# Two-layer transformer trunk with gated linear attention, attention and feed-forward blocks

A Trainium2 kernel in Tile, and a series of changes to it. Each change is traced through the code, then its result is given.

The kernel runs two layers over 256 tokens of width 1024, held as two halves of 128 tokens in `h`. Weights stream from HBM in the order of `plan`: each unit outside the pairs is loaded into a `raw` tile and split by ScalarE and VectorE into a high and a low part in `wh` and `wl` tiles (four slots each), and TensorE forms each product from three matmuls (`mm3`). Activations are normalised, transposed through PSUM and split into the `big` tiles of a `Split` such as `uT`; PSUM results share the eight `acc` slots. Side work sits in generator tasks that `tick()` advances after groups of matmuls, so the point at which a task emits its instructions is counted in ticks. Semaphores are drawn from the order in which the code writes and reads each tile, and `on` also keeps the start-up instructions of one engine in emission order.

## The inputs

The reference program's inputs, by name, type and shape:

~~~text
x: float32 [1, 256, 1024]
p: float32 [2, 1, 256, 256]
g_mix_pre: float32 [2, 1024]
w_in: float32 [2, 1024, 6688]
w_alpha_up: float32 [2, 2, 16, 512]
b_alpha: float32 [2, 2, 512]
g_gla_out: float32 [2, 256]
g_q_norm: float32 [2, 128]
g_k_norm: float32 [2, 128]
w_o_gla: float32 [2, 1024, 1024]
w_o_attn: float32 [2, 1024, 1024]
w_out: float32 [2, 1024, 1024]
g_mix_post: float32 [2, 1024]
g_ffn_pre: float32 [2, 1024]
w_ffn_in: float32 [2, 1024, 5632]
w_ffn_out: float32 [2, 2816, 1024]
g_ffn_post: float32 [2, 1024]
w_ple_proj: float32 [2, 256, 1024]
w_ple_gate: float32 [2, 1024, 1024]
g_ple_post: float32 [2, 1024]
~~~

## The kernel

This version passes the check below. Parts that the changes do not touch are left out, as marked.

~~~python
import math
from contextlib import ExitStack, nullcontext
from itertools import chain
import concourse.bass as bass
import concourse.tile as tile
from concourse import mybir
from concourse._compat import with_exitstack
from concourse.masks import make_identity
F32 = mybir.dt.float32
F32R = mybir.dt.float32r
BF16 = mybir.dt.bfloat16
AF = mybir.ActivationFunctionType
ALU = mybir.AluOpType
AX = mybir.AxisListType
P = 128
T = 256
D = 1024
DEPTH = 2
EPS = 1e-6
SCRATCH = 1024
AHEAD, EMPTY, EMPTY_FIRST = 400, 100, 1600
WAIT, WAIT_FIRST, WAIT_NEXT, WAIT_H, WAIT_FFN, WAIT_MIX = 6, 4, 9, 5, 4, 3
W = dict(r=5, z=6, s0=4, s=3, s1=9, o0=1, o=1, k=4, q=3, a0=1, a1=4, a2=4, a3=1, g=6)
STEPS_FIRST = "00 10 01 11 02 12 03 13".split()
STEPS = "00 01 02 10 03 11 12 13".split()
HIDDEN = 2816
NBLK = HIDDEN // 256
FFN = "uu12u34u5u67" "uo12o34o5o67" "poo12o345o67"
PLAIN, PAIRS = (4, 5, 10), (2, 6, 8)
OUT = (0, 1, 2, 3, 4, 5, 10, 6, 7, 8, 9)
WAIT_PAIR, WAIT_LAST = 9, (3, 4)
UNIT = 2112
RQ = ((0, 288), (288, 672), (672, 1056))
C_GQ, C_GK, C_GV, C_GG, C_RA = 0, 512, 1024, 2048, 3072
C_AQ, C_AK, C_GA, C_GB = 3104, 4128, 4640, 5664
@with_exitstack
def trunk_kernel(ctx: ExitStack, tc: tile.TileContext, a: dict, out: bass.AP):
    nc = tc.nc
    PSUM = bass.MemoryType.PSUM
    cp = ctx.enter_context(tc.tile_pool(name="cp", bufs=1))
    rawp = ctx.enter_context(tc.tile_pool(name="rawp", bufs=2))
    wp = ctx.enter_context(tc.tile_pool(name="wp", bufs=4))
    bigp = ctx.enter_context(tc.tile_pool(name="bigp", bufs=9))
    b4p = ctx.enter_context(tc.tile_pool(name="b4p", bufs=10))
    smp = ctx.enter_context(tc.tile_pool(name="smp", bufs=4))
    accp = ctx.enter_context(tc.tile_pool(name="accp", bufs=8, space=PSUM))
    uid = [0]
    part = ["start"]
    def nm(s):
        uid[0] += 1
        return f"{s}_{part[0]}_{uid[0]}"
    def big(dt=F32):
        return bigp.tile([P, 2048], dt, tag="big", name=nm("big"))
    def mid(dt=F32):
        return b4p.tile([P, 1024], dt, tag="mid", name=nm("mid"))
    def acc():
        return accp.tile([P, 512], F32, tag="acc", name=nm("acc"))
    def aux():
        return accp.tile([P, 512], F32, tag="acc", name=nm("aux"))
    def t512():
        return smp.tile([P, 512], F32, tag="t512", name=nm("t512"), bufs=5)
    def small(n, tag, bufs=None):
        return smp.tile([P, n], F32, tag=tag, name=nm(tag), **({"bufs": bufs} if bufs else {}))
    def mm(o, lhsT, rhs, start, stop):
        return nc.tensor.matmul(o, lhsT, rhs, start=start, stop=stop)
    def mm3(o, l, r, start, stop):
        (lh, ll), (rh, rl) = l, r
        mm(o, lh, rh, start, False)
        mm(o, lh, rl, False, False)
        mm(o, ll, rh, False, stop)
    def vmul(out, in0, in1):
        nc.vector.tensor_tensor(out=out, in0=in0, in1=in1, op=ALU.mult)
    def vsub(out, in0, in1):
        nc.vector.tensor_tensor(out=out, in0=in0, in1=in1, op=ALU.subtract)
    def split(hi, lo, src):
        nc.scalar.copy(hi, src)
        vsub(lo, src, hi.bitcast(F32))
    h = cp.tile([P, 2, D], F32, tag="h", name="h")
    line = {}
    def on(e, f, *args, **kw):
        with tc.issue_after(line[e].ins) if e in line else nullcontext():
            line[e] = f(*args, **kw)
    keep = cp.tile([P, 512], BF16, tag="keep", name="keep")
    on("dve", nc.vector.memset, keep, 1.0)
    on("dve", nc.vector.memset, keep.rearrange("p (c t) -> p c t", t=P)[:, :, 0:1], 0.0)
    gmix = mid()
    def load_gain(c0, c1):
        on("dma", nc.sync.dma_start, gmix[:, c0:c1], a["g_mix_pre"][0, c0:c1].unsqueeze(0).broadcast_to([P, c1 - c0]))
    def load_x(hf):
        for j in range(2):
            c = slice(j * 512, (j + 1) * 512)
            on("dma", nc.sync.dma_start, h[:, hf, c], a["x"][0, hf * P : (hf + 1) * P, c])
    ident = cp.tile([P, P], F32, tag="ident", name="ident")
    make_identity(nc, ident)
    neghalf = cp.tile([P, 8], F32, tag="neghalf", name="neghalf")
    nc.gpsimd.memset(neghalf, -0.5)
    def unit(w, kh, c0):
        return lambda t: [
            (
                t[:, :2048].rearrange("p (k c) -> p k c", c=512),
                w[kh * 512 : (kh + 1) * 512, c0 : c0 + 512].rearrange("(k p) c -> p k c", p=P),
            )
        ]
    def unit_gate_up(w, kh, b):
        return lambda t: [
            (
                t[:, :2048].rearrange("p (k c) -> p k c", c=512)[:, :, s * 256 : (s + 1) * 256],
                w[kh * 512 : (kh + 1) * 512, s * HIDDEN + b * 256 : s * HIDDEN + (b + 1) * 256].rearrange(
                    "(k p) c -> p k c", p=P
                ),
            )
            for s in range(2)
        ]
    def unit_rows(w, n, c0=0, c1=D, parts=1):
        if parts == 2:
            return lambda t: [
                (t[:, k * (c1 - c0) : (k + 1) * (c1 - c0)], w[(2 * n + k) * P : (2 * n + k + 1) * P, c0:c1])
                for k in range(2)
            ]
        return lambda t: [
            (
                t[:, : 2 * (c1 - c0)].rearrange("p (k c) -> p k c", k=2),
                w[n * 256 : (n + 1) * 256, c0:c1].rearrange("(k p) c -> p k c", p=P),
            )
        ]
    plan = []
    for l in range(DEPTH):
        w = a["w_in"][l]
        plan += [unit_rows(w, n, C_RA, C_RA + 1056, 2 if l + n == 0 else 1) for n in range(4)]
        for c0 in (C_AK, C_GQ, C_GK, C_GV, C_GV + 512, C_GG, C_GG + 512, C_GA, C_GA + 512, C_GB, C_GB + 512):
            plan += [unit(w, kh, c0) for kh in range(2)]
        for j in range(2):
            for wo in (a["w_o_gla"][l], a["w_o_attn"][l]):
                plan += [unit(wo, kh, j * 512) for kh in range(2)]
        plan += [unit(a["w_out"][l], kh, j * 512) for kh in range(2) for j in range(2)]
        w = a["w_ffn_in"][l]
        blocks = [[unit_gate_up(w, kh, b) for kh in range(2)] for b in range(NBLK)]
        plan += blocks[0] + blocks[1]
        plains = [u for b in PLAIN for u in blocks[b]]
        pairs = [[unit(w, kh, c + b * 256) for kh in range(2) for c in (0, HIDDEN)] for b in PAIRS]
        outs = [unit_rows(a["w_ffn_out"][l], n) for n in OUT]
        for x in FFN.replace("p", ""):
            if x == "1":
                pair = pairs.pop(0)
            plan.append(plains.pop(0) if x == "u" else outs.pop(0) if x == "o" else (pair, int(x)))
        plan += outs
        plan += [unit_rows(a["w_ple_proj"][l], 0)]
        plan += [unit(a["w_ple_gate"][l], kh, j * 512) for kh in range(2) for j in range(2)]
    class Load:
        def __init__(self, make, own=None, waits=False):
            self.make, self.own, self.waits, self.raw, self.n = make, own, waits, None, 0
        def start(self):
            if self.own:
                self.raw = self.own()
            else:
                self.raw = rawp.tile([P, UNIT], F32, tag="raw", name=nm("raw"))
            return self.make(self.raw)
    class Stream:
        def __init__(self, depth):
            self.depth, self.held, self.room, self.ready, self.open = depth, 0, 0, [], False
            self.loads, self.jobs, self.lend = [], [], False
            pairs = {}
            for item in plan:
                if callable(item):
                    x = Load(item)
                    self.loads.append(x)
                    self.jobs.append(lambda x=x: self.plain(x))
                else:
                    units, n = item
                    if n == 1:
                        b11, b12, b21, b22 = units
                        x, z = (Load(b, lambda tag=tag: self.lent(tag), tag == "wh") for b, tag in ((b11, "wh"), (b12, "wl")))
                        y, q = Load(b22, big), Load(b21)
                        pairs[id(units)] = x, y, z, q
                        self.loads += [x, y, z]
                    if n == 5:
                        self.loads.append(q)
                    self.jobs.append(lambda p=pairs[id(units)], n=n: self.step(n, *p))
        def lent(self, tag):
            if tag == "wh":
                self.held += 1
                self.lend = False
            return wp.tile([P, UNIT], F32R, tag=tag, name=nm("lent")).bitcast(F32)
        def load(self, between=lambda: None):
            self.room += 1
            self.start(between)
        def start(self, between=lambda: None):
            while self.loads and (self.lend or not self.loads[0].waits) and (self.loads[0].own or self.room):
                x = self.loads.pop(0)
                self.room -= not x.own
                moves = x.start()
                for dst, src in moves:
                    if self.open:
                        nc.sync.dma_start(dst, src)
                    else:
                        on("dma", nc.sync.dma_start, dst, src)
                    between()
                x.n = sum(math.prod(dst.shape[1:]) for dst, _ in moves)
        def put(self, x, parts=2):
            wh = wp.tile([P, UNIT], F32R, tag="wh", name=nm("wh"))
            wl = wp.tile([P, UNIT], F32R, tag="wl", name=nm("wl"))
            self.ready.append((wh, wl))
            self.held += 1
            cuts = [slice(j * x.n // parts, (j + 1) * x.n // parts) for j in range(parts)]
            return [(wh[:, c], wl[:, c], x.raw[:, c]) for c in cuts]
        def pieces(self):
            return self.jobs.pop(0)()
        def plain(self, x):
            return self.put(x)
        def made(self, x):
            for piece in self.put(x):
                split(*piece)
# ... lines 213 to 235 left out
        def fill(self):
            while self.open and self.held < self.depth and self.jobs:
                pieces = self.jobs.pop(0)()
                for piece in pieces or ():
                    split(*piece)
                if pieces:
                    self.load()
        def take(self):
            self.fill()
            return self.ready.pop(0)
        def done(self, n=1):
            self.held -= n
            self.start()
            self.fill()
    ws = Stream(4)
    def gain(v, t, n):
        nc.sync.dma_start(t[:, :n], v.unsqueeze(0).broadcast_to([P, n]))
        return t[:, :n]
    class Task:
        def __init__(self, gen, name, group=None):
            self.gen, self.name, self.left, self.over, self.group = gen, name, 0, False, group
            tasks.append(self)
            self.go()
        def go(self):
            kept, part[0] = part[0], self.name
            self.left = next(self.gen, None)
            part[0] = kept
            if self.left is None:
                self.over = True
                tasks.remove(self)
        def need(self):
            while not self.over:
                self.go()
    tasks = []
    def tick():
        for t in list(tasks):
            t.left -= 1
            if t.left <= 0:
                t.go()
    class Split:
        def __init__(self):
            self.t = {}
            self.makers = {0: [], 1: []}
        def at(self, k, n, t0, tn):
            if k // 4 not in self.t:
                self.t[k // 4] = big(F32R).rearrange("p (k s t) -> p k s t", s=2, t=T)
            t = self.t[k // 4]
            return [t[:, k % 4 : k % 4 + n, s, t0 : t0 + tn] for s in range(2)]
        def need(self, hf, k=None):
            kept = []
            for t in self.makers[hf]:
                if k is None or t.group in (None, k // 4):
                    t.need()
                else:
                    kept.append(t)
            self.makers[hf] = kept
        def put(self, src, k, n, t0, tn):
            split(*self.at(k, n, t0, tn), src.rearrange("p (k t) -> p k t", t=tn))
        def tok(self, k, hf):
            return [t[:, 0, :] for t in self.at(k, 1, hf * P, P)]
        def all(self, k):
            return [t[:, 0, :] for t in self.at(k, 1, 0, T)]
    def transpose_in(sp, src, k, n, hf, plain=None):
        ps = aux()
        for i in range(n):
            nc.tensor.transpose(ps[:, i * P : (i + 1) * P], src[:, i * P : (i + 1) * P], ident)
        with tc.high_priority(AHEAD):
            sp.put(ps[:, : n * P], k, n, hf * P, P)
        if plain is not None:
            nc.scalar.copy(plain, ps[:, : n * P])
    last_pow = [None]
    def in_turn():
        return tc.issue_after(last_pow[0].ins) if last_pow[0] is not None else nullcontext()
    def inv_sqrt(t, n, mul, add):
        with in_turn():
            nc.gpsimd.tensor_scalar(out=t, in0=t, scalar1=mul, scalar2=add, op0=ALU.mult, op1=ALU.add)
        last_pow[0] = nc.gpsimd.tensor_tensor(out=t, in0=t, in1=neghalf[:, :n], op=ALU.pow)
# ... lines 313 to 337 left out
    def scale_gain(out, in0, r, g):
        nc.vector.scalar_tensor_tensor(out=out, in0=in0, scalar=r, in1=g, op0=ALU.mult, op1=ALU.mult)
    def halves(t):
        return [t[:, j * 512 : (j + 1) * 512] for j in range(2)]
    def turn_in(sp, x, hf, wait, plain=None):
        def turn():
            yield wait
            for j, y in enumerate(halves(x)):
                transpose_in(sp, y, 4 * j, 4, hf, plain and plain[j])
        sp.makers[hf].append(Task(turn(), part[0]))
    def pre_norm(g, hf, sp, wait=WAIT, plain=None):
        x, gs = halves(h[:, hf, :]), halves(g)
        with tc.high_priority(AHEAD):
            xn = mid()
            r = row_rstd(x)
            for j, y in enumerate(halves(xn)):
                scale_gain(y, x[j], r, gs[j])
        turn_in(sp, xn, hf, wait, plain)
    def post_norm_add(parts, g, hf, behind=None, store=None):
        with tc.high_priority(AHEAD):
            yt = mid()
            r = row_rstd(parts, behind)
            cuts, c = [], 0
            for src in parts:
                cuts.append(slice(c, c + src.shape[-1]))
                c += src.shape[-1]
            for j, (src, c) in enumerate(zip(parts, cuts)):
                with tc.issue_after(last_square[0].ins) if j and len(parts) == 3 and behind is not None else nullcontext():
                    vmul(yt[:, c], src, g[:, c])
            for c in cuts if store else (slice(0, 512), slice(512, 1024)):
                x = h[:, hf, c]
                nc.vector.scalar_tensor_tensor(out=x, in0=yt[:, c], scalar=r, in1=x, op0=ALU.mult, op1=ALU.add)
                if store:
                    store(c)
    def amode(o, sp, hf, k0, w, first, last, c0=0):
        wh, wl = (t[:, :2048].rearrange("p (k c) -> p k c", c=512)[:, :, c0 : c0 + o.shape[-1]] for t in w)
        sp.need(hf, k0)
        for k in range(4):
            mm3(o, sp.tok(k0 + k, hf), (wh[:, k, :], wl[:, k, :]), first and k == 0, last and k == 3)
            if k % 2 and (k == 3 or o.shape[-1] == 512):
                tick()
    def wmode(os_, sp, k0, w, first, last):
        wh, wl = (t[:, :2048].rearrange("p (k c) -> p k c", c=512) for t in w)
        for hf in range(2):
            sp.need(hf, k0)
        for f in range(4):
            o = os_[f // 2][:, (f % 2) * T : (f % 2 + 1) * T]
            s = slice(f * P, (f + 1) * P)
            for k in range(4):
                mm3(
                    o, (wh[:, k, s], wl[:, k, s]), sp.all(k0 + k),
                    first and k == 0 and f % 2 == 0, last and k == 3 and f % 2 == 1,
                )
            tick()
    def times(o, act, first=True):
        wh, wl = (t[:, :2048].rearrange("p (k c) -> p k c", c=512) for t in ws.take())
        for k in range(4):
            (ah, al), h, lo = act(k), wh[:, k, :], wl[:, k, :]
            for n, (x, y) in enumerate(((ah, h), (ah, lo), (al, h))):
                nc.tensor.matmul(
                    o, x, y, start=first and k + n == 0, stop=k == 3 and n == 2, skip_group_check=not first
                )
            if k % 2:
                tick()
        ws.done()
    def sums(x):
        made = []
        def make():
            yield 1
            (a11, a12), (a21, a22) = x
            s2 = t512()
            vsub(a22, a21, a22)
            vsub(s2, a11, a22)
            vsub(a12, a12, s2)
            yield 1
            vsub(a21, a21, a11)
            for s in (a12, a22, a21, s2):
                parts = halves(mid(F32R))
                split(*parts, s)
                made.append([p.rearrange("p (k t) -> p k t", t=P) for p in parts])
                yield 1
        return made, Task(make(), part[0])
    def seven(sp, forms, gated):
        made, task = forms
        quad = lambda hf, j: lambda k: sp.tok(4 * j + k, hf)
        form = lambda i: lambda k: [p[:, k, :] for p in made[i]]
        def add(out, x, y):
            nc.vector.tensor_tensor(out=out, in0=x, in1=y, op=ALU.add)
        (p1, v), (p3, p7) = (halves(mid()) for _ in range(2))
        c11 = acc()
        times(c11, quad(0, 0))
        nc.scalar.copy(p1, c11)
        yield
        task.need()
        o = acc()
        times(o, form(0))
        nc.scalar.copy(p3, o)
        yield
        p5 = acc()
        times(p5, form(1))
        yield
        o = acc()
        times(o, form(2))
        nc.scalar.copy(p7, o)
        yield
        o = acc()
        times(o, form(3))
        vsub(v, o, p1)
# ... lines 446 to 457 left out
    def project_t(sp):
        o = [acc(), acc()]
        for kh in range(2):
            wmode(o, sp, kh * 4, ws.take(), kh == 0, kh == 1)
            ws.done()
        return o
    def project(sp):
        o = [acc(), acc()]
        for kh in range(2):
            w = ws.take()
            for hf in range(2):
                amode(o[hf], sp, hf, kh * 4, w, kh == 0, kh == 1)
            ws.done()
        return o
    def by_half(sp, then):
        us = {}
        for hf in range(2):
            o = [acc(), acc()]
            if hf == 1:
                o = [o[0], o[1][:, 0:256], acc()[:, 0:256]]
            for kh in range(2):
                for j in range(2):
                    if hf == 0:
                        us[kh, j] = ws.take()
                for j, t in enumerate(o):
                    amode(t, sp, hf, kh * 4, us[kh, min(j, 1)], kh == 0, kh == 1, 256 * (j == 2))
                    if hf == 1 and j != 1:
                        ws.done()
            then(hf, o)
    def rope_tables(l):
        ropes = []
        tab = mid()
        cosT, sinT = (tab[:, i * 256 : (i + 1) * 256].rearrange("p (s d) -> p s d", d=P) for i in range(2))
        nc.sync.dma_start(cosT, a["rope_cos"].rearrange("(s p) d -> p s d", p=P))
        nc.sync.dma_start(sinT, a["rope_sin"].rearrange("(s p) d -> p s d", p=P))
        for i, gname in enumerate(("g_q_norm", "g_k_norm")):
            gn = gain(a[gname][l], tab[:, 512 + i * P : 512 + (i + 1) * P], P)
            rt = small(512, f"rope{i}", 1)
            ct, sn = (t.rearrange("p (s d) -> p s d", d=P) for t in (rt[:, 0:256], rt[:, 256:512]))
            nc.gpsimd.tensor_tensor(out=ct, in0=cosT, in1=gn.unsqueeze(1).broadcast_to([P, 2, P]), op=ALU.mult)
            quad = lambda t: t.rearrange("p (x y i) -> p x y i", x=2, y=2)
            for y in range(2):
                for hf in range(2):
                    nc.gpsimd.tensor_tensor(
                        out=quad(sn[:, hf, :])[:, :, y, :],
                        in0=quad(sinT[:, hf, :])[:, :, y, :],
                        in1=quad(gn)[:, :, 1 - y, :],
                        op=ALU.mult,
                    )
            ropes.append((ct, sn))
        return ropes
    def up_weights(l):
        up = mid()[0:81, :].rearrange("p (d c) -> p d c", d=2)
        wup = mid(F32R)[0:81, :].rearrange("p (d c) -> p d c", d=2)
        nc.gpsimd.memset(up, 0.0)
        for r in (0, 32, 64):
            nc.sync.dma_start(up[r : r + 16], a["w_alpha_up"][l].rearrange("d r c -> r d c"))
            nc.sync.dma_start(up[r + 16 : r + 17], a["b_alpha"][l].unsqueeze(0))
        nc.scalar.copy(wup, up)
        vsub(wup[64:81], up[64:81], wup[64:81].bitcast(F32))
        return wup
    load_x(0)
    load_gain(0, 256)
    load_x(1)
    ws.load()
    load_gain(256, 1024)
    ws.load()
    (ah, al, a_raw), (bh, bl, b_raw) = ws.pieces()
    warm = accp.tile([P, 512], F32, tag="acc", name="warm")
    def warm_up(n):
        for _ in range(n):
            on("pe", mm, warm, keep[:, 0:P], keep, True, True)
    warm_up(13)
    uT = Split()
    ss, rs, xn = [small(2, "ss") for _ in range(2)], [small(1, "rstd") for _ in range(2)], [mid(), mid()]
    hv = lambda hf, j: h[:, hf, j * 512 : (j + 1) * 512]
    def square(hf, j):
        on("act", nc.scalar.activation, t512(), hv(hf, j), AF.Square, scale=1.0 / 32.0, accum_out=ss[hf][:, j : j + 1])
    def rstd(hf):
        on("pool", nc.gpsimd.tensor_scalar,
           out=rs[hf], in0=ss[hf][:, 0:1], scalar1=ss[hf][:, 1:2], scalar2=EPS, op0=ALU.add, op1=ALU.add)
        on("pool", nc.gpsimd.tensor_tensor, out=rs[hf], in0=rs[hf], in1=neghalf[:, 0:1], op=ALU.pow)
        last_pow[0] = line["pool"]
    def normed(hf, k, n):
        c = slice(k * P, (k + n) * P)
        on("dve", nc.vector.scalar_tensor_tensor, out=xn[hf][:, c], in0=h[:, hf, c], scalar=rs[hf],
           in1=gmix[:, c], op0=ALU.mult, op1=ALU.mult)
    def split_here(hi, lo, src):
        on("act", nc.scalar.copy, hi, src)
        on("dve", nc.vector.tensor_tensor, out=lo, in0=src, in1=hi.bitcast(F32), op=ALU.subtract)
    def turn(hf, k, n):
        ps = aux()
        for i in range(n):
            on("pe", nc.tensor.transpose, ps[:, i * P : (i + 1) * P], xn[hf][:, (k + i) * P : (k + i + 1) * P], ident)
        return *uT.at(k, n, hf * P, P), ps[:, : n * P].rearrange("p (k t) -> p k t", t=P)
    def turned(hf, k, n):
        split_here(*turn(hf, k, n))
    def start():
        first, rest = slice(0, 288), slice(288, 1056)
        for hf in range(2):
            for j in range(2):
                square(hf, j)
        rstd(0)
        normed(0, 0, 2)
        turned(0, 0, 2)
        warm_up(4)
        split_here(ah[:, first], al[:, first], a_raw[:, first])
        rstd(1)
        normed(1, 0, 2)
        split_here(ah[:, rest], al[:, rest], a_raw[:, rest])
        split_here(bh[:, first], bl[:, first], b_raw[:, first])
        split_here(bh[:, rest], bl[:, rest], b_raw[:, rest])
        ws.load()
        unit_c, unit_d = ws.pieces()
        yield 3
        turned(1, 0, 2)
        normed(0, 2, 2)
        normed(1, 2, 2)
        yield 2
        split_here(*unit_c)
        turned(0, 2, 2)
        split_here(*unit_d)
        turned(1, 2, 2)
        ws.load()
        for hf in range(2):
            normed(hf, 4, 4)
        yield 2
        for piece in ws.pieces():
            split_here(*piece)
        ws.load()
        ws.open = True
        ws.fill()
        yield WAIT_FIRST
        for hf in range(2):
            turned(hf, 4, 4)
    Task(start(), part[0])
    raT = cp.tile([81, 2, T], F32R, tag="raT", name="raT")
    last_act, wup_next = None, None
    for l in range(DEPTH):
        part[0] = f"{l}rq"
        after_start = tc.issue_after(line["dma"].ins) if l == 0 else nullcontext()
        if l == 0:
            with after_start:
                ropes = rope_tables(0)
            wup = up_weights(0)
        if last_act is not None:
            with tc.issue_after(last_act.ins):
                lntab = nc.scalar.preload_act_table_set("natural_log_exp_and_others")
        else:
            lntab = nc.scalar.preload_act_table_set("natural_log_exp_and_others")
        def rope(src, n, tabs, hf, dst):
            ct, sn = tabs
            t2 = t512()
            hv = lambda t: t[:, : n * P].rearrange("p (h d) -> p h d", d=P)
            vmul(hv(dst), hv(src), ct[:, hf, :].unsqueeze(1).broadcast_to([P, n, P]))
            quad = lambda t: t.rearrange("p h (x y i) -> p h x y i", x=2, y=2)
            vmul(
                quad(hv(t2)),
                quad(hv(src))[:, :, :, ::-1, :],
                quad(sn[:, hf, :].unsqueeze(1)).broadcast_to([P, n, 2, 2, 32]),
            )
            nc.vector.tensor_tensor(out=hv(dst), in0=hv(dst), in1=hv(t2), op=ALU.add)
        def head_ss(src, n, junk, ss):
            for i in range(n):
                s = slice(i * P, (i + 1) * P)
                nc.scalar.activation(junk[:, s], src[:, s], AF.Square, accum_out=ss[:, i : i + 1])
        def put_ranks(o, hf):
            r = t512()[:, 0:192].rearrange("p (d r) -> p d r", d=2)
            nc.gpsimd.memset(r, 0.0)
            for c in (16, 80):
                nc.gpsimd.memset(r[:, :, c : c + 1], 1.0)
            src = o[:, 0:32].rearrange("p (d r) -> p d r", d=2)
            with tc.high_priority(EMPTY):
                nc.vector.tensor_copy(r[:, :, 0:16].bitcast(F32R), src)
                vsub(r[:, :, 32:48].bitcast(F32R), src, r[:, :, 0:16])
                nc.vector.tensor_copy(r[:, :, 64:80], r[:, :, 0:16])
            yield W["r"]
            ps = aux()
            for d in range(2):
                nc.tensor.transpose(ps[0:81, d * P : (d + 1) * P], r[:, d, 0:81], ident)
            nc.vector.tensor_copy(
                raT[:, :, hf * P : (hf + 1) * P], ps[0:81, 0 : 2 * P].rearrange("p (d t) -> p d t", d=2)
            )
        qrs, qss, ranks = [], [], []
        us = []
        for hf in range(2):
            qrs.append(mid())
            qss.append(small(8, "qss", 2))
        def put_q(hf, b, o):
            qr, ss = qrs[hf], qss[hf]
            with tc.high_priority(EMPTY if l else EMPTY_FIRST):
                if b == 0:
                    ranks.append(Task(put_ranks(o, hf), part[0]))
                c0, c1 = RQ[b]
                lo = 32 if b == 0 else 0
                n, hd = (c1 - c0 - lo) // P, max(c0 - 32, 0) // P
                src, dst = o[:, lo : c1 - c0], qr[:, hd * P : (hd + n) * P]
                head_ss(src, n, dst, ss[:, hd : hd + n])
                inv_sqrt(ss[:, hd : hd + n], n, 1.0, P * EPS)
                rope(src, n, ropes[0], hf, dst)
        def rq_step(o, hf, b, u):
            c0, c1 = RQ[b]
            uT.need(hf)
            for k in range(2):
                s = slice(k * 1056 + c0, k * 1056 + c1)
                mm3(
                    o[:, : c1 - c0], uT.tok(2 * u + k, hf), [t[:, s] for t in us[u]],
                    u == 0 and k == 0, u == 3 and k == 1,
                )
            tick()
# ... lines 668 to 740 left out
        def turn_p(pr_):
            res = []
            for s in range(2):
                ps = aux()
                for i in range(4):
                    nc.tensor.transpose(ps[:, i * P : (i + 1) * P], pr_[:, i, s * P : (s + 1) * P], ident)
                pT = halves(mid(F32R))
                split(pT[0], pT[1], ps)
                res.append(pT)
            return res
# ... lines 751 to 776 left out
        def attention():
            for g_ in range(2):
                part[0] = f"{l}at{g_}"
                yield from attend(g_)
# ... lines 781 to 833 left out
        def scores(hd):
            pr, i = hd // 2, hd % 2
            dg, off = aux(), aux()
            for d in range(2):
                qd, kd, qf, kf = ops[pr, d]
                for s in range(2):
                    c = (2 * d + s) * P
                    mm(dg[:, c : c + P], kd[:, 2 * i + s, :], qd[:, 2 * i + s, :], True, True)
                mm(off[:, d * P : (d + 1) * P], kf[:, i, :], qf[:, i, :], True, True)
            s1t = t512()
            s1 = s1t.rearrange("p (d s t) -> p d s t", d=2, t=P)
            sth, stl = (t[:, hd] for t in sc)
            nc.scalar.copy(s1t, dg)
            split(sth[:, 2:4, :], stl[:, 2:4, :], off[:, 0:256].rearrange("p (s t) -> p s t", t=P))
            nc.gpsimd.affine_select(
                out=s1[:, 0], in_=s1[:, 0], compare_op=ALU.is_ge, fill=0.0, base=0,
                pattern=[[0, 2], [1, P]], channel_multiplier=-1,
            )
            nc.gpsimd.affine_select(
                out=s1[:, 1], in_=s1[:, 1], compare_op=ALU.is_ge, fill=0.0, base=0,
                pattern=[[0, 2], [-1, P]], channel_multiplier=1,
            )
            nc.vector.tensor_tensor(out=s1[:, 0], in0=s1[:, 0], in1=s1[:, 1], op=ALU.add)
            split(sth[:, 0:2, :], stl[:, 0:2, :], s1[:, 0])
        ggla = gain(a["g_gla_out"][l], small(256, "ggla", 1), 256)
        on = big().rearrange("p (s c) -> p s c", s=2)
        def outputs(hf, pr):
            o = aux()
            ss = small(8, "hss")
            for i in range(2):
                hd = 2 * pr + i
                c = slice(hd * 256, (hd + 1) * 256)
                oh = o[:, i * 256 : (i + 1) * 256]
                for s in range(2):
                    idx = hf if s == hf else (2 if s == 0 else 3)
                    mm3(oh, [t[:, hd, idx, :] for t in sc], [t[:, s, c] for t in v], s == 0, s == 1)
                nc.scalar.activation(
                    on[:, hf, c], oh, AF.Square, scale=1.0 / 16.0, accum_out=ss[:, i : i + 1]
                )
            inv_sqrt(ss[:, 0:2], 2, 1.0, EPS)
            for i in range(2):
                hd = 2 * pr + i
                scale_gain(
                    on[:, hf, hd * 256 : (hd + 1) * 256], o[:, i * 256 : (i + 1) * 256], ss[:, i : i + 1], ggla
                )
        v = []
        def gla():
            decays(0)
            yield W["z"]
            decays(1)
            yield W["s0"]
            sc.extend(big(F32R).rearrange("p (h s t) -> p h s t", h=4, t=P) for _ in range(2))
            for hd in range(4):
                scores(hd)
                yield W["s1"] if hd == 1 else W["s"]
            while not valued[0]:
                yield 1
            yield W["o0"]
            for hf in range(2):
                for pr in range(2):
                    outputs(hf, pr)
                    yield W["o"]
            ws.depth = 4
        valued = [False]
        gla = Task(gla(), f"{l}gla")
        part[0] = f"{l}v"
        v.extend(
            wp.tile([P, UNIT], F32R, tag=tag, name=nm("v"))[:, :2048].rearrange("p (s c) -> p s c", s=2)
            for tag in ("wh", "wl")
        )
        for j in range(2):
            for hf, o in enumerate(project(uT)):
                split(*(t[:, hf, j * 512 : (j + 1) * 512] for t in v), o)
        valued[0] = True
        part[0] = f"{l}gg"
        gg = big().rearrange("p (s c) -> p s c", s=2)
        for j in range(2):
            o = project(uT)
            for hf in range(2):
                nc.scalar.copy(gg[:, hf, j * 512 : (j + 1) * 512], o[hf])
        gT = Split()
        def out_gate():
            while not (gla.over and attention.over):
                yield 1
            for hf in range(2):
                sg = mid()
                with tc.issue_after(last_exp[0].ins):
                    nc.scalar.activation(sg, gg[:, hf, :], AF.Sigmoid)
                for j, t in enumerate(halves(sg)):
                    s = slice(j * 512, (j + 1) * 512)
                    vmul(t, t, gg[:, hf, s])
                    vmul(t, t, on[:, hf, s])
                turn_in(gT, sg, hf, W["g"])
        ogate = Task(out_gate(), f"{l}gg")
        part[0] = f"{l}gate"
        sgate = []
        for br in range(2):
            t = big().rearrange("p (s c) -> p s c", s=2)
            for j in range(2):
                for hf, o in enumerate(project(uT)):
                    with tc.issue_after(last_exp[0].ins):
                        nc.scalar.activation(t[:, hf, j * 512 : (j + 1) * 512], o, AF.Sigmoid)
            sgate.append(t)
        part[0] = f"{l}merge"
        mixT = Split()
        ogate.need()
        for j in range(2):
            for br, src in enumerate((gT, aT)):
                for hf, o in enumerate(project(src)):
                    sl = [s[:, hf, j * 512 : (j + 1) * 512] for s in sgate]
                    vmul(sl[br], o, sl[br])
                    if br == 1:
                        nc.vector.tensor_tensor(out=sl[0], in0=sl[0], in1=sl[1], op=ALU.add)
                        def turn(src=sl[0], j=j, hf=hf):
                            yield WAIT_MIX
                            transpose_in(mixT, src, 4 * j, 4, hf)
                        mixT.makers[hf].append(Task(turn(), part[0], j))
        if l + 1 < DEPTH:
            ropes = rope_tables(l + 1)
# ... lines 953 to 957 left out
        def after_out(hf, o):
            post_norm_add(o, gpost, hf)
            pre_norm(gpre, hf, u2, plain=plain[hf])
# ... lines 961 to 963 left out
        us = [[ws.take() for _ in range(2)] for _ in range(2)]
        def turned(src, k, n, hf, wait=WAIT_FFN):
            def turn():
                yield wait
                transpose_in(hid, src, k, n, hf)
            hid.makers[hf].append(Task(turn(), part[0], k // 4))
# ... lines 970 to 983 left out
        def block(b):
            sg = t512()
            o = [acc(), acc()]
            for kh in range(2):
# ... lines 988 to 991 left out
                if kh == 1:
                    for hf in range(2):
                        c = slice(hf * 256, (hf + 1) * 256)
                        nc.scalar.activation(sg[:, c], o[hf][:, 0:256], AF.Silu)
                        vmul(sg[:, c], o[hf][:, 256:512], sg[:, c])
                    def turn():
                        yield WAIT_FFN
                        ps = aux()
                        for k in range(2):
                            for hf in range(2):
                                nc.tensor.transpose(
                                    ps[:, k * T + hf * P : k * T + (hf + 1) * P],
                                    sg[:, hf * 256 + k * P : hf * 256 + (k + 1) * P], ident,
                                )
                        with tc.high_priority(AHEAD):
                            hid.put(ps, 2 * b, 2, 0, T)
# ... lines 1008 to 1010 left out
                yield
        def pair(b):
            def gated(hf, gate, up):
                sg = t512()
                nc.scalar.activation(sg, gate, AF.Silu)
                vmul(sg, up, sg)
                turned(sg, 2 * b, 4, hf, WAIT_LAST[hf] if b == PAIRS[-1] else WAIT_PAIR)
            return seven(u2, forms, gated)
# ... lines 1019 to 1032 left out
        def turn_p_in():
            yield 16
            ps = aux()
            for k in range(2):
                for hf in range(2):
                    nc.tensor.transpose(
                        ps[:, k * T + hf * P : k * T + (hf + 1) * P], pin[:, hf, k * P : (k + 1) * P], ident
                    )
            split(pT[0], pT[1], ps.rearrange("p (k t) -> p k t", t=T))
# ... lines 1042 to 1114 left out
_INS = [
# ... lines 1116 to 1119 left out
def _rope_tables():
    import numpy as np
    t = np.arange(T)
    inv = (np.float32(10000.0) ** (-np.arange(0, 64, 2, dtype=np.float32) / np.float32(64))).astype(np.float32)
    pos = np.stack([t // 64, t % 64], axis=1).astype(np.float32)
    ang = (pos[:, :, None] * inv[None, None, :]).astype(np.float32)
    c, s = np.cos(ang), np.sin(ang)
    cos = np.stack([c, c], axis=2).reshape(T, P).astype(np.float32)
    sin = np.stack([-s, s], axis=2).reshape(T, P).astype(np.float32)
    return cos, sin
def kernel(**inputs):
# ... lines 1131 to 1139 left out
    for name, arr in named:
        arr = _np.ascontiguousarray(arr)
        arrays[f"in_{name}_dram"] = arr
        aps[name] = nc.dram_tensor(
            f"in_{name}_dram", arr.shape, _mybir.dt.from_np(arr.dtype), kind="ExternalInput"
        ).ap()
    out = nc.dram_tensor("out_0_dram", (1, T, D), _mybir.dt.float32, kind="ExternalOutput").ap()
# ... lines 1147 to 1151 left out
~~~

## The check

Each version is built for the chip and then run in the instruction-level simulator with its race detector on. The run must end, and the outputs must be finite and agree with the reference within bounds. A version can fail by a data race (a PSUM bank conflict among them), a semaphore race, a deadlock, NaN or inf, wrong values, a read of memory that it has not written, or a refusal by the build. The simulator fills memory that was never written with NaN and refuses most reads of bytes that still belong to an earlier tile. Tile gives a tile its slot at its first write; tiles of one tag take their slots in the order in which the code first writes them, while other ready work may be reordered; a deadlock over slots is found when the kernel is built.

## Change 1, to the kernel above

~~~diff
--- before.py
+++ after.py
@@ -565,19 +565,19 @@
         rstd(1)
         normed(1, 0, 2)
         split_here(ah[:, rest], al[:, rest], a_raw[:, rest])
+        yield 1
+        turned(1, 0, 2)
         split_here(bh[:, first], bl[:, first], b_raw[:, first])
         split_here(bh[:, rest], bl[:, rest], b_raw[:, rest])
         ws.load()
         unit_c, unit_d = ws.pieces()
-        yield 3
-        turned(1, 0, 2)
         normed(0, 2, 2)
         normed(1, 2, 2)
-        yield 2
+        yield 3
+        turned(0, 2, 2)
         split_here(*unit_c)
-        turned(0, 2, 2)
+        turned(1, 2, 2)
         split_here(*unit_d)
-        turned(1, 2, 2)
         ws.load()
         for hf in range(2):
             normed(hf, 4, 4)
~~~

The change moves `turned(1, 0, 2)` and the splits into `bh` and `bl` behind a new `yield 1`, and regroups the later transposes around one `yield 3`. Two things are to be checked: whether `bh` and `bl` are written before the first `rq_step` that reads them, and whether chunks 2 and 3 of `uT` and the pieces `unit_c` and `unit_d` are written before the steps that read them.

`put` cuts one unit into two pieces, so `ah` and `bh` are columns 0 to 1055 and 1056 to 2111 of one `wh` tile, the first unit, read as `us[0]`. `Task(start(), part[0])` runs `start()` to its first yield only. That is now `yield 1`, behind the splits into `ah` and ahead of both splits into `bh`.

The generator resumes from `tick()`, which `rq_step` calls in its last line, after its matmuls. `uT.need(hf)` does not advance it, because the start task is not in `uT.makers`. The first call with u = 0 takes `slice(k * 1056 + c0, k * 1056 + c1)`, so at k = 1 it reads columns from 1056 on. No earlier write to them exists, so no wait is drawn.

Chunks 2 and 3 and `unit_c`, `unit_d` now come after 1 + 3 = 4 ticks, where the kernel takes 3 + 2 = 5, and `normed` for those columns precedes them. That place holds. The break is the first unit's `wh` tile, whose second half the first `rq_step` reads while it is unwritten.

Verdict: it reads memory that it has not written, or goes out of bounds.

Result: the version read memory that it had not written, or went out of bounds.

~~~text
RuntimeError: Attempt to read data for sbuf tensor wh_start_4_99 (id: 13) accessed memory that's uninitialized
~~~

## Change 2, to the kernel above

~~~diff
--- before.py
+++ after.py
@@ -569,15 +569,13 @@
         split_here(bh[:, rest], bl[:, rest], b_raw[:, rest])
         ws.load()
         unit_c, unit_d = ws.pieces()
-        yield 3
-        turned(1, 0, 2)
         normed(0, 2, 2)
         normed(1, 2, 2)
-        yield 2
+        yield 3
+        turned(0, 2, 2)
         split_here(*unit_c)
-        turned(0, 2, 2)
+        turned(1, 2, 2)
         split_here(*unit_d)
-        turned(1, 2, 2)
         ws.load()
         for hf in range(2):
             normed(hf, 4, 4)
~~~

The change removes the first `yield 3` and `turned(1, 0, 2)` from `start()`, and reorders the remaining transposes and splits behind a single `yield 3`. Two things are to be checked: whether `unit_c`, `unit_d` and chunks 2 and 3 of `uT` are written before `rq_step` reads them, and whether chunks 0 and 1 of `uT` for half 1 are written before `rq_step` reads them.

`unit_c` and `unit_d` are the two halves of the second unit. With one `yield 3`, their splits and `turned(0, 2, 2)`, `turned(1, 2, 2)` are emitted at the third tick; the kernel reaches them after 3 + 2 = 5. `normed(0, 2, 2)` and `normed(1, 2, 2)` fill columns 256 to 511 of both `xn` tiles before that yield. All of them are written no later than in the kernel, so this place holds.

`turned(hf, k, n)` writes chunks k to k + n - 1 of `uT` at tokens `hf * P` on. The calls that remain are `turned(0, 0, 2)`, `turned(0, 2, 2)`, `turned(1, 2, 2)` and `turned(hf, 4, 4)` for both halves. None covers chunks 0 and 1 of half 1, and the result of `normed(1, 0, 2)` is never transposed.

Chunks 0 to 3 share one `big` tile, which has its slot from `turned(0, 0, 2)`. `rq_step` with hf = 1 and u = 0 reads `uT.tok(0, 1)`, tokens 128 to 255 of chunk 0. `uT.need(1)` runs only tasks in `makers[1]`, and the start task is not there. The matmul reads a part of that `big` tile that no instruction ever writes.

Verdict: it reads memory that it has not written, or goes out of bounds.

Result: the version read memory that it had not written, or went out of bounds.

~~~text
RuntimeError: Attempt to read data for sbuf tensor big_start_17_135 (id: 25) accessed memory that's uninitialized
~~~

## Change 3, to the kernel above

This one passes the check and is taken as given; later changes start from it.

~~~diff
--- before.py
+++ after.py
@@ -80,12 +80,8 @@
     def on(e, f, *args, **kw):
         with tc.issue_after(line[e].ins) if e in line else nullcontext():
             line[e] = f(*args, **kw)
-    keep = cp.tile([P, 512], BF16, tag="keep", name="keep")
-    on("dve", nc.vector.memset, keep, 1.0)
-    on("dve", nc.vector.memset, keep.rearrange("p (c t) -> p c t", t=P)[:, :, 0:1], 0.0)
-    gmix = mid()
-    def load_gain(c0, c1):
-        on("dma", nc.sync.dma_start, gmix[:, c0:c1], a["g_mix_pre"][0, c0:c1].unsqueeze(0).broadcast_to([P, c1 - c0]))
+    grow = mid()[0:1, :]
+    on("dma", nc.sync.dma_start, grow, a["g_mix_pre"][0].unsqueeze(0))
     def load_x(hf):
         for j in range(2):
             c = slice(j * 512, (j + 1) * 512)
@@ -516,18 +512,21 @@
         nc.scalar.copy(wup, up)
         vsub(wup[64:81], up[64:81], wup[64:81].bitcast(F32))
         return wup
+    ones = mid()[0:1, 0:P]
+    nc.gpsimd.memset(ones, 1.0)
     load_x(0)
-    load_gain(0, 256)
-    load_x(1)
+    x1 = [lambda: load_x(1)]
+    ws.load(lambda: x1 and x1.pop()())
     ws.load()
-    load_gain(256, 1024)
-    ws.load()
-    (ah, al, a_raw), (bh, bl, b_raw) = ws.pieces()
-    warm = accp.tile([P, 512], F32, tag="acc", name="warm")
+    unit_a, unit_b = ws.pieces()
+    warm, gps = accp.tile([P, 512], F32, tag="acc", name="warm"), [aux(), aux()]
     def warm_up(n):
         for _ in range(n):
-            on("pe", mm, warm, keep[:, 0:P], keep, True, True)
-    warm_up(13)
+            on("pe", nc.tensor.transpose, warm[:, 0:P], ident, ident)
+    warm_up(6)
+    for dst, src in zip(gps, halves(grow)):
+        on("pe", mm, dst, ones, src, True, True)
+    warm_up(3)
     uT = Split()
     ss, rs, xn = [small(2, "ss") for _ in range(2)], [small(1, "rstd") for _ in range(2)], [mid(), mid()]
     hv = lambda hf, j: h[:, hf, j * 512 : (j + 1) * 512]
@@ -539,41 +538,35 @@
         on("pool", nc.gpsimd.tensor_tensor, out=rs[hf], in0=rs[hf], in1=neghalf[:, 0:1], op=ALU.pow)
         last_pow[0] = line["pool"]
     def normed(hf, k, n):
-        c = slice(k * P, (k + n) * P)
+        c, cg = slice(k * P, (k + n) * P), slice(k % 4 * P, (k % 4 + n) * P)
         on("dve", nc.vector.scalar_tensor_tensor, out=xn[hf][:, c], in0=h[:, hf, c], scalar=rs[hf],
-           in1=gmix[:, c], op0=ALU.mult, op1=ALU.mult)
+           in1=gps[k // 4][:, cg], op0=ALU.mult, op1=ALU.mult)
     def split_here(hi, lo, src):
         on("act", nc.scalar.copy, hi, src)
         on("dve", nc.vector.tensor_tensor, out=lo, in0=src, in1=hi.bitcast(F32), op=ALU.subtract)
-    def turn(hf, k, n):
+    def turned(hf, k, n):
         ps = aux()
         for i in range(n):
             on("pe", nc.tensor.transpose, ps[:, i * P : (i + 1) * P], xn[hf][:, (k + i) * P : (k + i + 1) * P], ident)
-        return *uT.at(k, n, hf * P, P), ps[:, : n * P].rearrange("p (k t) -> p k t", t=P)
-    def turned(hf, k, n):
-        split_here(*turn(hf, k, n))
+        split_here(*uT.at(k, n, hf * P, P), ps[:, : n * P].rearrange("p (k t) -> p k t", t=P))
     def start():
-        first, rest = slice(0, 288), slice(288, 1056)
-        for hf in range(2):
-            for j in range(2):
-                square(hf, j)
+        square(0, 0)
+        square(0, 1)
         rstd(0)
         normed(0, 0, 2)
+        split_here(*unit_a)
+        square(1, 0)
         turned(0, 0, 2)
+        normed(0, 2, 2)
         warm_up(4)
-        split_here(ah[:, first], al[:, first], a_raw[:, first])
+        square(1, 1)
         rstd(1)
-        normed(1, 0, 2)
-        split_here(ah[:, rest], al[:, rest], a_raw[:, rest])
-        split_here(bh[:, first], bl[:, first], b_raw[:, first])
-        split_here(bh[:, rest], bl[:, rest], b_raw[:, rest])
+        split_here(*unit_b)
         ws.load()
+        normed(1, 0, 4)
         unit_c, unit_d = ws.pieces()
         yield 3
         turned(1, 0, 2)
-        normed(0, 2, 2)
-        normed(1, 2, 2)
-        yield 2
         split_here(*unit_c)
         turned(0, 2, 2)
         split_here(*unit_d)
@@ -591,6 +584,9 @@
         for hf in range(2):
             turned(hf, 4, 4)
     Task(start(), part[0])
+    keep = cp.tile([P, 512], BF16, tag="keep", name="keep")
+    nc.gpsimd.memset(keep, 1.0)
+    nc.gpsimd.memset(keep.rearrange("p (c t) -> p c t", t=P)[:, :, 0:1], 0.0)
     raT = cp.tile([81, 2, T], F32R, tag="raT", name="raT")
     last_act, wup_next = None, None
     for l in range(DEPTH):
@@ -894,6 +890,7 @@
                     outputs(hf, pr)
                     yield W["o"]
             ws.depth = 4
+            ws.lend = True
         valued = [False]
         gla = Task(gla(), f"{l}gla")
         part[0] = f"{l}v"
~~~

## Change 4, on top of change 3

~~~diff
--- before.py
+++ after.py
@@ -567,7 +567,9 @@
         unit_c, unit_d = ws.pieces()
         yield 3
         turned(1, 0, 2)
+        normed(0, 2, 2)
         split_here(*unit_c)
+        normed(1, 2, 2)
         turned(0, 2, 2)
         split_here(*unit_d)
         turned(1, 2, 2)
@@ -890,7 +892,6 @@
                     outputs(hf, pr)
                     yield W["o"]
             ws.depth = 4
-            ws.lend = True
         valued = [False]
         gla = Task(gla(), f"{l}gla")
         part[0] = f"{l}v"
~~~

The change adds `normed(0, 2, 2)` and `normed(1, 2, 2)` after the first yield of `start()` and removes `ws.lend = True` from the end of `gla`. Two things are to be checked: whether `gps[0]` can stay live until the added reads without blocking the `acc` slots, and whether `ws.lend` is still set elsewhere before the loads marked `waits` are needed.

The added `normed` calls read `gps[0]`, since `k // 4` is 0, and run at the third tick. By then the first writes of tag `acc` are `warm`, `gps[0]`, `gps[1]`, the `aux` of `turned(0, 0, 2)`, three `rq_step` outputs and the `aux` of `turned(1, 0, 2)`: eight tiles for eight slots. `turned(0, 2, 2)` and `turned(1, 2, 2)` need two more. `warm` and the first `aux` supply them, as their last uses lie before the first yield. The added reads need `h`, `rs` and `gps[0]`, and `on` puts them behind the subtracts of `turned(1, 0, 2)` and `unit_c`, so they wait on neither of the two new tiles. They rewrite columns 256 to 511 of each `xn` with the same product, ahead of the transposes that read them.

The loads marked `waits` belong to the feed-forward pairs; `plan` makes no others. The kernel printed at the top has the same pairs, ends `gla` with `ws.depth = 4` alone, and passes the check. `lend` starts False and `start` holds such a load while it stays so, so that kernel must set it outside `gla`. This diff removes only the line in `gla`, and that admission remains.

Verdict: it passes the check.

Result: the version passed the check.

## Change 5, on top of change 3

~~~diff
--- before.py
+++ after.py
@@ -29,6 +29,7 @@
 PLAIN, PAIRS = (4, 5, 10), (2, 6, 8)
 OUT = (0, 1, 2, 3, 4, 5, 10, 6, 7, 8, 9)
 WAIT_PAIR, WAIT_LAST = 9, (3, 4)
+GATES = "uuu1u2m34m5m67m"
 UNIT = 2112
 RQ = ((0, 288), (288, 672), (672, 1056))
 C_GQ, C_GK, C_GV, C_GG, C_RA = 0, 512, 1024, 2048, 3072
@@ -123,11 +124,14 @@
     for l in range(DEPTH):
         w = a["w_in"][l]
         plan += [unit_rows(w, n, C_RA, C_RA + 1056, 2 if l + n == 0 else 1) for n in range(4)]
-        for c0 in (C_AK, C_GQ, C_GK, C_GV, C_GV + 512, C_GG, C_GG + 512, C_GA, C_GA + 512, C_GB, C_GB + 512):
+        for c0 in (C_AK, C_GQ, C_GK, C_GV, C_GV + 512, C_GG, C_GG + 512):
             plan += [unit(w, kh, c0) for kh in range(2)]
-        for j in range(2):
-            for wo in (a["w_o_gla"][l], a["w_o_attn"][l]):
-                plan += [unit(wo, kh, j * 512) for kh in range(2)]
+        by_block = lambda w, c: [unit(w, kh, c + j * 512) for j in range(2) for kh in range(2)]
+        gates, merges = by_block(w, C_GA), by_block(a["w_o_gla"][l], 0)
+        pair = [unit(w, kh, C_GB + j * 512) for kh in range(2) for j in range(2)]
+        for x in GATES:
+            plan.append(gates.pop(0) if x == "u" else merges.pop(0) if x == "m" else (pair, int(x)))
+        plan += by_block(a["w_o_attn"][l], 0)
         plan += [unit(a["w_out"][l], kh, j * 512) for kh in range(2) for j in range(2)]
         w = a["w_ffn_in"][l]
         blocks = [[unit_gate_up(w, kh, b) for kh in range(2)] for b in range(NBLK)]
@@ -400,7 +404,7 @@
         made = []
         def make():
             yield 1
-            (a11, a12), (a21, a22) = x
+            (a11, a12), (a21, a22) = x() if callable(x) else x
             s2 = t512()
             vsub(a22, a21, a22)
             vsub(s2, a11, a22)
~~~

The change reorders the gate and merge weights in `plan` by `GATES`, turns the `C_GB` units into a seven-step pair, and lets `sums` accept a callable. Two things are to be checked: whether the gate and merge loops take units in the number, form and order that `plan` now supplies, and whether the new pair's `lent` tiles can get their `wh` and `wl` slots.

The gate loop calls `project(uT)` for 2 branches and 2 values of j, two takes each: 8. The merge loop takes 8 more, and the diff edits neither. The plan used to supply 16 plain units here. `GATES` now gives 4 `u` and 4 `m`, `w_o_attn` gives 4, and the pair adds seven step jobs. `seven`, which consumes a pair, shows five `times` calls with one `ws.take()` each, so there are at least 17 entries for 16 takes. The weights also reach the wrong products, but wrong values show only in the final comparison.

Where the lent tiles wait for the `ws.lend = True` in `gla`, `v` does not keep them from a slot: it is last read in `outputs`, ahead of that line.

The takes now lag the plan, so the first `rq_step` unit of layer 1 is an entry of layer 0. Past its first four, every layer 0 unit fills 2048 columns, and `amode`, `wmode` and `times` read no more. `rq_step` with k = 1, b = 2 reads columns 1728 to 2111. Only the 2112-wide units at a layer's head write 2048 to 2111, so those bytes of the `wh` slot still belong to an earlier tile.

Verdict: it reads memory that it has not written, or goes out of bounds.

Result: the version read memory that it had not written, or went out of bounds.

~~~text
RuntimeError: Attempt to read data for sbuf tensor wh_0ple_601_4020 (id: 450) accessed memory that's potentially conflicting with
  - wh_start_42_247 (line 200, id: 41)
~~~
